# A change to a kernel

A Trainium2 kernel in raw Bass. Each change is traced through the code before it is run; then its result is given, and at the end why.

## The inputs

From the reference program:

~~~python
D_MODEL = 1024
BATCH = 1
SEQ = 2048
DEPTH = 1
SSD_HEAD_DIM = 64
SSD_HEADS = D_MODEL // SSD_HEAD_DIM
D_SSD = SSD_HEADS * SSD_HEAD_DIM
SSD_GROUPS = 2
SSD_HEADS_PER_GROUP = SSD_HEADS // SSD_GROUPS
D_STATE = 128
SSD_CONV = 4
SSD_CHUNK = 128
CONV_DIM = D_SSD + 2 * SSD_GROUPS * D_STATE
GM_HEAD_DIM = 128
GM_HEADS = D_MODEL // GM_HEAD_DIM
D_GM = GM_HEADS * GM_HEAD_DIM
GM_CHUNK = 128
D_MIX = D_SSD + D_GM
N_IN = D_SSD + CONV_DIM + SSD_HEADS + 2 * D_GM
D_FF = ((8 * D_MODEL // 3 + 255) // 256) * 256
FF_CONV = 3
N_MOD = 6
EPS = 1e-6
kernel_name = "hybrid_ssd_gmlp_convffn_adaln"
_drawn_inputs = setup_inputs
def setup_inputs(seed: int = 0) -> dict:
    key = jax.random.key(seed)
    ks = jax.random.split(key, 24)
    f32 = jnp.float32
    L = DEPTH
    nrm = lambda k, shape, sc: jax.random.normal(k, shape, f32) * sc
    gain = lambda k, shape: 1.0 + 0.1 * jax.random.normal(k, shape, f32)
    dt0 = jnp.exp(jax.random.uniform(ks[9], (L, SSD_HEADS), f32, math.log(1e-3), math.log(1e-1)))
    return {
        "x": nrm(ks[0], (BATCH, SEQ, D_MODEL), 1.0),
        "c": nrm(ks[1], (BATCH, D_MODEL), 1.0),
        "ada_w": nrm(ks[2], (L, D_MODEL, N_MOD * D_MODEL), 0.5 * D_MODEL ** -0.5),
        "ada_b": nrm(ks[3], (L, N_MOD * D_MODEL), 0.01),
        "norm1_g": gain(ks[4], (L, D_MODEL)),
        "norm2_g": gain(ks[5], (L, D_MODEL)),
        "w_in": nrm(ks[6], (L, D_MODEL, N_IN), D_MODEL ** -0.5),
        "ssd_conv_w": nrm(ks[7], (L, SSD_CONV, CONV_DIM), SSD_CONV ** -0.5),
        "ssd_conv_b": nrm(ks[8], (L, CONV_DIM), 0.01),
        "ssd_dt_bias": dt0 + jnp.log(-jnp.expm1(-dt0)),
        "ssd_a_log": jnp.log(jax.random.uniform(ks[10], (L, SSD_HEADS), f32, 1.0, 16.0)),
        "ssd_d": gain(ks[11], (L, SSD_HEADS)),
        "ssd_norm_g": gain(ks[12], (L, D_SSD)),
        "gm_vnorm_g": gain(ks[13], (L, D_GM)),
        "gm_ws": nrm(ks[14], (L, GM_HEADS, GM_CHUNK, GM_CHUNK), GM_CHUNK ** -0.5),
        "gm_bs": gain(ks[15], (L, GM_HEADS, GM_CHUNK)),
        "gm_out_g": gain(ks[16], (L, D_GM)),
        "w_out": nrm(ks[17], (L, D_MIX, D_MODEL), D_MIX ** -0.5),
        "ff_up": nrm(ks[18], (L, D_MODEL, 2 * D_FF), D_MODEL ** -0.5),
        "ff_conv_w": nrm(ks[19], (L, FF_CONV, D_FF), FF_CONV ** -0.5),
        "ff_conv_b": nrm(ks[20], (L, D_FF), 0.01),
        "ff_down": nrm(ks[21], (L, D_FF, D_MODEL), D_FF ** -0.5),
        "final_g": gain(ks[22], (D_MODEL,)),
    }
def setup_inputs(seed=0):
    import zlib
    import numpy as np
    out = dict(_drawn_inputs(seed))
    spreads = {}
    factors = {'ada_b': 4.204,
     'ssd_conv_b': 8.0,
     'ssd_d': 3.812,
     'ssd_norm_g': 2.809,
     'gm_vnorm_g': 4.716,
     'gm_bs': 3.466,
     'gm_out_g': 2.724,
     'ff_conv_b': 37.749}
    for name, (base, spread) in spreads.items():
        noise = np.random.default_rng([zlib.crc32(name.encode()), seed]).standard_normal(out[name].shape)
        drawn = base * np.exp(spread * noise) if base else spread * noise
        out[name] = __import__('jax').numpy.asarray(drawn.astype(out[name].dtype))
    for name, factor in factors.items():
        out[name] = (out[name] * factor).astype(out[name].dtype)
    return out
~~~

## The kernel

This version passes the check below. Parts that the changes do not touch are left out, as marked.

~~~python
import concourse.bass as bass
from concourse import mybir
from contextlib import ExitStack
def hybrid_decoder_trunk(nc, x, c, ada_w, ada_b, norm1_g, norm2_g, w_in, ssd_conv_w, ssd_conv_b, ssd_dt_bias,
                         ssd_a_log, ssd_d, ssd_norm_g, gm_vnorm_g, gm_ws, gm_bs, gm_out_g, w_out, ff_up,
                         ff_conv_w, ff_conv_b, ff_down, final_g, out):
    F32, F32R, I32 = mybir.dt.float32, mybir.dt.float32r, mybir.dt.int32
    ALU, ACT = mybir.AluOpType, mybir.ActivationFunctionType
    P, W = 128, 512
    _, SEQ, D = x.shape
    BT = W
    NB, NT = SEQ // BT, BT // P
    KD = D // P
    NH = ssd_d.shape[1]
# ... lines 15 to 17 left out
    KX = CONV // P
    GH = gm_ws.shape[1]
    DFF = ff_down.shape[1]
    KF = DFF // P
# ... lines 22 to 25 left out
    XBC, UV, Z, OUT = 0, 3 * KD, 7 * KD, 9 * KD
    MU = 13 * KD
    G_UV, G_Z, G_OUT, GROUPS = 3, 7, 9, 11
    S_Z, S_OUT = 3, 5
    STAGED = 28
    CONVS = KX
    RING, LEAD, LAST = 4, 3, 2
    assert MU % RING == 0 and XBC % RING == UV % RING == Z % RING == OUT % RING == 0
    P1, P2, P6, P7, P4, P5, P3 = range(7)
    KH, QN, KG = KD // 2, KF // 2, KF // 2
    assert QN == KG == 11 and KH == 4
    UP_ORDER = [(0, P1), (0, P2), (1, P1), (1, P2)]
    UP_ORDER += [(q, p) for q in (0, 1) for p in (P6, P7, P4, P5, P3)]
    UP_ORDER += [(q, p) for q in range(2, QN) for p in range(7)]
    NUP = len(UP_ORDER)
# ... lines 41 to 43 left out
    ND = 7 * KG
# ... lines 45 to 47 left out
    def mix0(b):
        return b * MU + (b // 2) * FU
# ... lines 50 to 53 left out
    with ctx:
        place = [nc.sbuf_base + 31 & ~31]
        def fixed(name, shape, dt, at=None):
# ... lines 57 to 59 left out
            if at is None:
                at = place[0]
# ... lines 62 to 66 left out
        x2, x2_at = fixed("x2", [P, NT, D], F32)
# ... lines 68 to 70 left out
        KB = 1024
# ... lines 72 to 86 left out
        dex, _ = fixed("dex", [P, 2, NH], F32, r_at + 78 * KB + 512)
        y_sb, _ = fixed("y_sb", [P, NT, D], F32, r_at + 80 * KB)
# ... lines 89 to 95 stand in the diff
        acsT, _ = fixed("acsT", [NH, BT], F32, xn_at)
# ... lines 97 to 109 left out
        xn23, _ = fixed("xn23", [P, 2, D], F32, s_at)
        acc, acc_at = fixed("acc", [P, 2, W], F32)
        vg_bc, _ = fixed("vg_bc", [P, D], F32, acc_at)
        g_bc, g_at = fixed("g_bc", [P, D], F32)
# ... lines 114 to 124 left out
        for n, at in enumerate((s_at, r_at + 32 * KB)):
# ... lines 126 to 143 left out
        state, st_at = fixed("state", [P, D], F32)
        wsT, _ = fixed("wsT", [P, GH, P], F32)
        ident, _ = fixed("ident", [P, P], F32)
        tri, _ = fixed("tri", [P, P], F32)
        wdt, _ = fixed("wdt", [P, 2 * KD * NH + P - 2 * NH], F32R)
        wdt_parts = wdt[:, 0:2 * KD * NH].rearrange("p (k g n) -> p k g n", k=KD, g=2)
        R_CONVW, R_CONVB = 0, 4 * KX
        R_SN, R_GO, R_N1, R_N2 = 5 * KX, 5 * KX + KD, 5 * KX + 2 * KD, 5 * KX + 3 * KD
        ROWS_A = 5 * KX + 4 * KD
        R_FW, R_FB, R_BS, R_AB = 0, 3 * KF, 4 * KF, 4 * KF + GH
        ROWS_B = 4 * KF + GH + 4 * KD
        assert ROWS_A <= P and ROWS_B <= P
        col_a, _ = fixed("col_a", [P, ROWS_A], F32)
        col_b, _ = fixed("col_b", [P, ROWS_B], F32)
        C_SH1, C_SC1, C_SH2, C_SC2 = 0, KD, 2 * KD, 3 * KD
        mod_c, _ = fixed("mod_c", [P, 4 * KD], F32)
        halo_x, _ = fixed("halo_x", [P, KX, 3], F32)
        halo_f, _ = fixed("halo_f", [P, KF, 2], F32)
        small, _ = fixed("small", [P, 3, NH], F32)
        stats, _ = fixed("stats", [P, 2, 6], F32)
        stats2, _ = fixed("stats2", [P, NT, 2, 6], F32)
        fstats, _ = fixed("fstats", [P, 2, NT, 2, 6], F32)
        mv, _ = fixed("mv", [P, 8, 2], F32)
# ... lines 167 to 169 left out
        c_act, _ = fixed("c_act", [P, KD], F32)
        zeros, _ = fixed("zeros", [NH, P], F32, xn_at + 6 * KB)
        assert place[0] <= nc.sbuf_usable_end, (place[0], nc.sbuf_usable_end)
        rows_a, _ = fixed("rows_a", [P, P], F32, st_at)
        rows_b, _ = fixed("rows_b", [P, P], F32, st_at + 512)
        wdt_raw, _ = fixed("wdt_raw", [P, KD, NH], F32, st_at + KB)
        c_rows, _ = fixed("c_rows", [KD, P], F32, st_at + 1536)
        ws_raw, _ = fixed("ws_raw", [P, GH, P], F32, g_at)
        mod_sum, _ = fixed("mod_sum", [P, 4, D], F32, x2_at)
        assert MODS == 6 * D
        mpair = [ctx.enter_context(nc.psum_tensor(f"main{i}", [P, 2, W], F32)) for i in range(2)]
        pair = [ctx.enter_context(nc.psum_tensor(f"pair{i}", [P, 2, W], F32)) for i in range(2)]
        sets = mpair + pair
        main = [mpair[i // 2][:, i % 2, :] for i in range(4)]
        aux = [pair[i // 2][:, i % 2, :] for i in range(4)]
# ... lines 185 to 198 left out
        w_used = sem("w_used")
        bank_done = sem("bank_done")
        evacuated = sem("evacuated")
        stage_used = sem("stage_used")
        conv_done = sem("conv_done")
        silu_done = sem("silu_done")
        x_in = sem("x_in")
# ... lines 206 to 208 left out
        h_hi_ok, h_lo_ok = sem("h_hi_ok"), sem("h_lo_ok")
# ... lines 210 to 226 left out
        const_ok, rows_in, small_in, pro_dma = sem("const_ok"), sem("rows_in"), sem("small_in"), sem("pro_dma")
        ada_in = [sem(f"ada_in{i}") for i in range(ADA_RING)]
        ada_summed, gate_mm = sem("ada_summed"), sem("gate_mm")
        h_full_ok = sem("h_full_ok")
        gate_ok, gate_stored = sem("gate_ok"), sem("gate_stored")
        c_in, c_tr = sem("c_in"), sem("c_tr")
        col_tr, col_ok, cact_ok, ws_tr, ws_ok, mod_col = (sem(n) for n in (
            "col_tr", "col_ok", "cact_ok", "ws_tr", "ws_ok", "mod_col"))
        wdt_h, a_exp = sem("wdt_h"), sem("a_exp")
        ready = sem("ready")
        pe_past = sem("pe_past")
        dve_step = sem("dve_step")
# ... lines 239 to 262 left out
        y20_ok = sem("y20_ok")
# ... lines 264 to 270 stand in the diff
            return len([o for o in range(t) if t_set(o) == t_set(t)])
# ... lines 272 to 289 left out
        def _(sp):
# ... lines 291 to 303 left out
            def load_mixer(b, n, src):
# ... lines 305 to 308 left out
                else:
                    if b == 1 and n < RING:
                        store_split(MU - RING + n)
                        sp.wait_ge(hl_st[n], 16 * (MU // RING))
                    if b == 2 and n < RING:
                        sp.wait_ge(w_lo_ok, split_no(mix0(b) - RING + n) + 1 + RING)
                    sp.wait_ge(w_used, mix0(b) + n + 1)
# ... lines 316 to 318 left out
                load_mixer(b, n, rows(w_in, k)[:, COL_XBC + j * W:COL_XBC + (j + 1) * W])
# ... lines 320 to 329 stand in the diff
                xbc_unit(0, n)
            sp.dma_start(wdt_raw[:], w_in[0, :, COL_DT:COL_U].rearrange("(k p) n -> p k n", p=P)).then_inc(small_in, 16)
            for n, src in enumerate((ssd_a_log, ssd_d, ssd_dt_bias)):
                sp.dma_start(small[:, n, :], src.broadcast_to([P, NH])).then_inc(small_in, 16)
            for i in range(KD, ADA_RING):
                ada_load(i)
            for i in range(ADA_RING, 2 * KD):
                xbc_unit(0, i - ADA_RING + RING)
# ... lines 338 to 346 stand in the diff
            def k_pair(dst):
# ... lines 348 to 367 left out
            def store_x2(b, t):
                sp.wait_ge(stage_used, (b + 1) * STAGED + 4)
                sp.wait_ge(xn2_ok, 2 * b + 2)
                sp.wait_ge(xn_act_ok, 2 * b + 2)
                sp.dma_start(x2_d[b, t], x2[:, t, :]).then_inc(x2_st, 16)
            def store_y(s, half, t):
# ... lines 374 to 381 stand in the diff
                    sp.dma_start(h2_d[:, k * BT:(k + 2) * BT], raw1[:, k:k + 2, :].rearrange("p k t -> p (k t)")
# ... lines 383 to 387 left out
                if b < 2:
                    for t, at in zip(T_OF[b], T_AT[b]):
                        if n == at + 4:
                            t_store(t)
                        if n == at:
# ... lines 393 to 408 stand in the diff
                    if n == x2_at_unit:
# ... lines 410 to 416 left out
                        if b >= 2:
# ... lines 418 to 424 stand in the diff
                    t = n - OUT - 7
                    if t == 0:
                        sp.wait_ge(gm_tr, b * KD + KD)
                    sp.dma_start(xnew[:, t, :], xv[b + 1, t]).then_inc(x_in, 16)
# ... lines 429 to 544 left out
        def _(pool):
# ... lines 546 to 553 left out
            def low(g):
                pool.wait_ge(w_hi_ok, split_no(g) + 1)
                pool.wait_ge(w_used, g + 1)
                if RING <= g < MU:
                    pool.wait_ge(hl_st[g % RING], 16 * (g // RING))
                nc.gpsimd.tensor_tensor(w_lo[:, g % RING, :], w_raw[:, g % RING, :], w_hi[:, g % RING, :].bitcast(F32),
                                        ALU.subtract).then_inc(w_lo_ok, 1)
            def t_step(t, step):
# ... lines 562 to 566 left out
                dst, one, other, how = ((b12, b22, b12, ALU.subtract), (b11, b12, b11, ALU.add),
                                        (b21, b11, b21, ALU.subtract), (b22, b22, b11, ALU.subtract))[step]
# ... lines 569 to 577 stand in the diff
                low(n)
# ... lines 579 to 581 left out
            def final_step(s, step):
                half, c, i = ((0, 0, 0), (0, 0, 1), (1, 0, 0), (1, 0, 1), (1, 1, 0), (1, 1, 1))[step]
                cols = slice(c * W, (c + 1) * W)
# ... lines 585 to 618 left out
        @block.scalar
# ... lines 620 to 627 stand in the diff
                              (R_GO, KD, gm_out_g[0].rearrange("(j p) -> j p", p=P)),
                              (R_N1, KD, norm1_g[0].rearrange("(j p) -> j p", p=P)),
                              (R_N2, KD, norm2_g[0].rearrange("(j p) -> j p", p=P))):
                act.dma_start(rows_a[r:r + n, :], src).then_inc(rows_in, 16)
# ... lines 632 to 667 left out
            def xn2_last(b):
                act.wait_ge(rstd_ok, b + 1)
                for c in (slice(0, W), slice(W, D)):
                    nc.scalar.activation(xn2[:, NT - 1, c], x2[:, NT - 1, c], ACT.Copy, scale=rstd[:, NT - 1:NT]
# ... lines 672 to 687 stand in the diff
            nc.scalar.activation(wdt_parts[:, :, 0, :], wdt_raw[:], ACT.Copy).then_inc(wdt_h, 1)
            def mixer(b):
                def bank_ready(G, last, i):
                    if i < 3:
                        act.wait_ge(bank_done, b * (3 * GROUPS) + (3 * G + i + 1))
                    else:
                        act.wait_ge(w_used, mix0(b) + last + 1 + RING)
# ... lines 695 to 702 left out
                def tap(kx):
                    act.wait_ge(evacuated, b * (4 * GROUPS) + kx + 5)
                    act.wait_ge(silu_done, b * CONVS + kx + 1)
                    nc.scalar.activation(acc[:, kx % 2, :], stage[:, kx % 4, HALO:], ACT.Identity,
                                         bias=col_a[:, R_CONVB + kx:R_CONVB + kx + 1],
                                         scale=col_a[:, R_CONVW + 3 * KX + kx:R_CONVW + 3 * KX + kx + 1]).then_inc(tap_x, 1)
                at = LEAD if b else KD
                for j in range(3):
                    for n in range(at, (j + 1) * KD + LEAD):
# ... lines 712 to 722 stand in the diff
                            act.dma_start(acs_d[b * NT:(b + 1) * NT].rearrange("c h l -> h c l"),
# ... lines 724 to 742 left out
                    at = (j + 1) * KD + LEAD + 4
                if b == 2:
                    act.wait_ge(y_stored, 16 * 2 * NT)
                for cc in range(NT):
                    n0, n1 = UV + cc * KD, UV + (cc + 1) * KD
                    at = max(at, n0 + LEAD)
# ... lines 749 to 794 left out
            def ffn(s):
# ... lines 796 to 832 left out
                def a_high(j):
                    p, k = j // KG, j % KG
                    src = {P1: g11, P2: g12, P6: None, P7: g11, P4: g22, P5: g21, P3: g12}[p]
                    src = s_tmp[:, k % 3, :] if src is None else src[:, k, :]
                    if p in (P1, P2, P4):
                        n = g_piece({P1: 0, P2: 1, P4: 3}[p], k)
                        act.wait_ge(g_ld[n % G_RING], g_full(s, n))
                    else:
                        act.wait_ge({P6: s2_ok, P7: s3_ok, P5: s1_ok, P3: s4_ok}[p], s * KG + k + 1)
                    if j >= RING:
                        act.wait_ge(w_used, f0 + DOWN + (j - RING) + 1 + RING)
                    elif j >= 2:
                        product_done(AT[(QN - 1, P7)])
                    elif s == 0:
                        act.wait_ge(t_st[1], 64 * (t_before(T_OF[2][-1]) + 1))
                    nc.scalar.activation(a_hi[j % RING][:], src, ACT.Copy).then_inc(a_hi_ok, 1)
                for n, (q, p) in enumerate(UP_ORDER):
# ... lines 850 to 872 left out
                        taps(q, 0)
# ... lines 874 to 887 stand in the diff
                        act.wait_ge(g_st, 32 * (s * QN + QN))
# ... lines 889 to 909 left out
        def _(dve):
            steps = [0]
            def link(ins):
                steps[0] += 1
                ins.then_inc(dve_step, 1)
                dve.wait_ge(dve_step, steps[0])
# ... lines 916 to 941 left out
            def h_lows(q, ks, banks, full_at):
                for k in ks:
                    dve.wait_ge(h_hi_ok, q * KD + (k + 1))
                    link(V.tensor_scalar(full_at[k % 2], banks[k % 4], mod_c[:, C_SC1 + k:C_SC1 + k + 1],
                                         mod_c[:, C_SH1 + k:C_SH1 + k + 1], ALU.mult, ALU.add))
                    V.tensor_tensor(h_lo[:, k, :], full_at[k % 2], h_hi[:, k, :].bitcast(F32),
                                    ALU.subtract).then_inc(h_lo_ok, 1)
# ... lines 949 to 956 left out
            def norm_x(p, tiles):
                for t in range(NT):
                    norm_stats(p, t, tiles[t])
                norm_scale(tiles)
            def ada_sum(i):
                first, k = 2 * (i // KD), i % KD
# ... lines 963 to 970 stand in the diff
                    V.tensor_scalar(dst, piece, c_act[:, k:k + 1], None, ALU.mult).then_inc(ada_summed, 1)
            def gate_sum(m):
# ... lines 973 to 979 stand in the diff
                    V.tensor_scalar(mod_sum[:, g, :], mod_sum[:, 2 + g, :], c_act[:, k:k + 1], None, ALU.mult
                                    ).then_inc(ada_summed, 1)
# ... lines 982 to 1018 stand in the diff
                fresh()
# ... lines 1020 to 1023 left out
                def dt_copy():
                    dve.wait_ge(dt_mm, b + 1)
                    V.tensor_copy(dtT[:], aux[3][0:2 * NH, :]).then_inc(dtT_ok, 1)
# ... lines 1027 to 1051 left out
                def scan():
# ... lines 1053 to 1055 left out
                    for t in range(NT):
                        s = slice(t * P, (t + 1) * P)
                        last = V.tensor_tensor_scan(acsT[:, s], daT[:, s], zeros[:], 0.0, ALU.add, ALU.add)
                    last.then_inc(acs_ok, 1)
                def acs_copy():
                    dve.wait_ge(acs_tr, b + 1)
                    V.tensor_copy(acs_t[:], aux[3][:, 0:NT * NH].rearrange("p (t h) -> p t h", h=NH)
# ... lines 1063 to 1069 stand in the diff
                if b:
                    dt_first()
# ... lines 1072 to 1084 left out
                def full(G, i):
                    dve.wait_ge(evacuated, b * (4 * GROUPS) + (4 * G + i + 5))
                for j in range(3):
                    for i in range(4):
                        kx = 4 * j + i
                        full(j, i)
                        conv(b * CONVS + (kx + 1), i, 4, halo_x[:, kx, :],
# ... lines 1092 to 1103 stand in the diff
                                            tri[:].unsqueeze(1).broadcast_to([P, 4, P]), ALU.mult).then_inc(ws_ok, 1)
                    if b and j == 0:
# ... lines 1106 to 1223 left out
                def residual_left():
# ... lines 1225 to 1228 left out
                    dve.wait_ge(stage_used, b * STAGED + (4 * (S_OUT + 1) + 4))
                    for t in range(NT):
                        V.bn_stats(stats2[:, t, 0, :], x2[:, t, 0:W])
                def residual_right():
                    def take(t):
                        if t < 3:
                            dve.wait_ge(bank_done, b * (3 * GROUPS) + (3 * (G_OUT + 1) + t + 1))
# ... lines 1236 to 1246 stand in the diff
                        link(V.bn_stats(stats2[:, t, 1, :], x2[:, t, W:D]))
# ... lines 1248 to 1266 stand in the diff
                residual_right()
                rms_rstd(NT, rstd_ok)
                dve.wait_ge(rstd_ok, b + 1)
                for c in (slice(0, W), slice(W, D)):
                    for t in range(NT - 1):
                        last = V.tensor_scalar(xn2[:, t, c], x2[:, t, c], rstd[:, t:t + 1], None, ALU.mult)
# ... lines 1273 to 1280 left out
            def low(s, j):
                p, k = j // KG, j % KG
                full_a = s_tmp[:, k % 3, :] if p == P6 else {P1: g11, P2: g12, P7: g11, P4: g22, P5: g21, P3: g12}[p][:, k, :]
                dve.wait_ge(a_hi_ok, s * ND + j + 1)
                V.tensor_tensor(a_lo[j % RING][:], full_a, a_hi[j % RING][:].bitcast(F32), ALU.subtract).then_inc(a_lo_ok, 1)
            def up(s):
# ... lines 1287 to 1350 left out
                for n, (q, p) in enumerate(UP_ORDER):
# ... lines 1352 to 1371 left out
                        op_low(s, P3, a12, range(2))
# ... lines 1373 to 1378 stand in the diff
                    if p == P7:
# ... lines 1380 to 1382 left out
            def down(s):
# ... lines 1384 to 1403 left out
                def collect(p):
# ... lines 1405 to 1409 left out
                    banks = (mpair, pair)[p % 2]
                    for turn in range(2 if p == P5 else 1):
                        for i in range(2):
# ... lines 1413 to 1417 left out
                            elif p == P7:
                                V.tensor_tensor(f, a, banks[i][:], ALU.add).then_inc(d_add, 1)
                            elif p == P4:
                                V.tensor_tensor(c21, f, banks[i][:], ALU.subtract).then_inc(d_add, 1)
                            elif p == P5 and turn == 0:
                                V.tensor_tensor(f, f, banks[i][:], ALU.add).then_inc(d_add, 1)
                            else:
                                V.tensor_tensor(a, a, banks[i][:], ALU.add).then_inc(d_add, 1)
                for j in range(ND):
# ... lines 1427 to 1433 stand in the diff
                    if k == 3 and p > P2:
# ... lines 1435 to 1463 left out
            def add_y(s, half, c):
                dve.wait_ge((fin_in, fin2_in)[half], 16 * NT * (s + 1))
                cols = slice(c * W, (c + 1) * W)
# ... lines 1467 to 1527 left out
        def _(pe):
            T = nc.tensor
# ... lines 1530 to 1538 stand in the diff
                        pe.wait_ge(h_lo_ok, q * KD + (k - 3))
                    for t in range(NT):
                        last = T.transpose(banks[k % 4][:, t * P:(t + 1) * P], tiles[t][:, k * P:(k + 1) * P], ident[:])
# ... lines 1542 to 1559 stand in the diff
                else:
                    pe.wait_ge(w_lo_ok, n + 1 + RING)
            def unit(b, n, G_at, first, last, mms):
                weights_in(b, n)
                for i in range(4):
                    if first:
                        pe.wait_ge(evacuated, G_at + (i + 1))
# ... lines 1567 to 1589 left out
            def mixer(b):
                def run(n, G, k, K, mms):
                    unit(b, n, b * (4 * GROUPS) + 4 * G, k == 0, k == K - 1, mms)
                def bank_by_bank(n0, K, ops):
                    for i in range(4):
                        for k in range(K - LAST, K):
# ... lines 1596 to 1599 left out
                            if i == 3:
                                ins.then_inc(w_used, 1)
                            elif k == K - 1:
                                ins.then_inc(bank_done, 1)
                if b:
                    pe.wait_ge(h_lo_ok, KD * (b + 1))
                for j in range(3):
                    for k in range(KD):
                        if b == 0 and j == 0:
# ... lines 1609 to 1621 stand in the diff
                                for p, a in enumerate((h_hi, h_lo)):
# ... lines 1623 to 1629 stand in the diff
                                last = T.transpose(aux[3][:, 2 * t * NH:2 * (t + 1) * NH], dtT[:, t * P:(t + 1) * P],
# ... lines 1631 to 1650 stand in the diff
                                last = T.transpose(aux[3][:, t * NH:(t + 1) * NH], acsT[:, t * P:(t + 1) * P],
                                                   ident[0:NH, 0:NH])
                            last.then_inc(acs_tr, 1)
                def chunk_scores(cc):
# ... lines 1655 to 1661 stand in the diff
                        pe.wait_ge(yd_used, b * NT + cc)
                    for k in range(KD):
                        T.transpose(aux[k // 4][:, (k % 4) * P:(k % 4 + 1) * P], xT[:, k, ts], ident[:])
                    for g in range(2):
                        T.transpose(aux[2][:, g * P:(g + 1) * P], bcT[:, g, ts], ident[:])
# ... lines 1667 to 1752 left out
                for j in range(2):
                    for k in range(2 * KD - (LAST if j and b % 2 else 0)):
# ... lines 1755 to 1758 left out
                        run(OUT + j * 2 * KD + k, G_OUT + j, k, 2 * KD, out_ops(k))
                        if j == 0 and k == 6:
# ... lines 1761 to 1769 stand in the diff
                        if b % 2 == 0 and j == 1 and k in (1, 7):
# ... lines 1771 to 1774 left out
                            h_transpose(b + 1, range(4) if k == 1 else range(4, KD), [xnew[:, t, :] for t in range(NT)], aux)
                if b % 2:
                    bank_by_bank(OUT + 2 * KD, 2 * KD, out_ops)
            def ffn(s):
# ... lines 1779 to 1794 left out
                for n, (q, p) in enumerate(UP_ORDER):
                    got = sets[UP_SET[n]]
                    set_free(n)
                    for kk in range(2):
# ... lines 1799 to 1804 left out
                        for i in range(2):
                            cols = slice(i * P, (i + 1) * P)
# ... lines 1807 to 1887 left out
~~~

## The check

Each version is built for the chip and then run in the instruction-level simulator with its race detector on. The run must end, and the outputs must be finite and agree with the reference within bounds. A version can fail by a data race, a semaphore race, a deadlock, NaN or inf, wrong values, a read of memory that it has not written, or a refusal by the build. The simulator fills memory that was never written with NaN and refuses most reads of bytes that still belong to an earlier tile.

## Change 1, to the kernel above

~~~diff
--- before.py
+++ after.py
@@ -89,7 +89,7 @@
         xnew, _ = fixed("xnew", [P, NT, D], F32, r_at + 32 * KB)
         raw0, _ = fixed("raw0", [P, KD, BT], F32, r_at)
         raw1, _ = fixed("raw1", [P, KD, BT], F32, r_at + 80 * KB + 32)
-        ADA_RING, ADA_FIRST, HF0 = 12, 4, 4
+        ADA_RING, ADA_FIRST, HF0, ADA_PE = 12, 4, 2, 2
         ada_t, _ = fixed("ada_t", [P, ADA_RING, 2 * D], F32, r_at)
         gate_rows, _ = fixed("gate_rows", [1, 2 * D], F32, r_at + 80 * KB)
         xn01, xn_at = fixed("xn01", [P, 2, D], F32)
@@ -264,7 +264,7 @@
         tap_x, xr_ok, r1_ok, fg_mul, d_bank = sem("tap_x"), sem("xr_ok"), sem("r1_ok"), sem("fg_mul"), sem("d_bank")
         GATE_AT = (20, 34, 42, 50, 58, 68, 78, 84)
         T_OF = (range(0), range(0, 20), range(20, 33))
-        T_AT = ((), [16 + 16 * i // 5 for i in range(20)], [18 + 19 * i // 2 for i in range(13)])
+        T_AT = ((), [7 + 4 * i for i in range(20)], [18 + 19 * i // 2 for i in range(13)])
         def t_set(t):
             return t % 2 if t < T_OF[2][0] else 1
         def t_before(t):
@@ -320,10 +320,12 @@
             def ada_load(i):
                 part, k = (0, 3)[i // KD], i % KD
                 if i >= ADA_RING:
-                    sp.wait_ge(ada_summed, i - ADA_RING + 1)
+                    sp.wait_ge(mod_col, 1)
                 sp.dma_start(ada_t[:, (i + ADA_FIRST) % ADA_RING, :],
                              ada_w[0, k * P:(k + 1) * P, part * D:(part + 2) * D]).then_inc(ada_in[i % ADA_RING], 16)
             sp.dma_start(c_rows[:], c[0].rearrange("(k p) -> k p", p=P)).then_inc(c_in, 16)
+            for t in range(NT):
+                sp.dma_start(xn01[:, t, :] if t < 2 else xn23[:, t - 2, :], x[0, t * P:(t + 1) * P, :]).then_inc(x_in, 16)
             for i in range(KD):
                 ada_load(i)
             for n in range(RING):
@@ -338,9 +340,9 @@
                 ada_load(i)
             sp.dma_start(ws_raw[:], gm_ws[0].rearrange("h t s -> t h s")).then_inc(pro_dma, 16)
             def gate_load(m):
-                sp.wait_ge(mod_col, 2)
+                sp.wait_ge(mod_col, 3)
                 if m >= 2:
-                    sp.wait_ge(ada_summed, 2 * KD + m - 1)
+                    sp.wait_ge(ada_summed, 2 * KD - ADA_PE + m - 1)
                 part, k = 2 + 3 * (m % 2), m // 2
                 sp.dma_start(mod_sum[:, 2 + m % 2, :], ada_w[0, k * P:(k + 1) * P, part * D:(part + 1) * D]
                              ).then_inc(ada_in[m % 2], 16)
@@ -374,8 +376,8 @@
                 sp.wait_ge(y2_ok if half else y20_ok, s * NT + t + 1)
                 sp.dma_start(ov[2 * s + half, t], x_half[half][:, t, :]).then_inc(y_stored, 16)
             def beside(b, n):
-                if b % 2 and 11 <= n < 11 + NT:
-                    store_x2(b - 1, n - 11)
+                if b % 2 and 3 <= n < 3 + NT:
+                    store_x2(b - 1, n - 3)
                 if b % 2 and 19 <= n < 19 + KH:
                     k = 2 * (n - 19)
                     sp.wait_ge(t2_ev, (b - 1) * KD + k + 2)
@@ -393,16 +395,16 @@
                             if t == T_OF[b][0]:
                                 sp.wait_ge(x2_st, 16 * NT * b)
                             t_load(t)
-                x2_at_unit = OUT + (17 if b else 21)
+                x2_at_unit = OUT + 17
                 if b == 0 and n in GATE_AT:
                     for m in (2 * GATE_AT.index(n), 2 * GATE_AT.index(n) + 1):
                         gate_load(m)
-                if b == 0 and n == OUT + 14:
+                if b == 0 and n == OUT + 12:
                     sp.wait_ge(y_tr, KD)
                     for g in range(2):
                         sp.dma_start(gate_rows[0:1, g * D:(g + 1) * D], ada_b[:, (2 + 3 * g) * D:(3 + 3 * g) * D]
                                      ).then_inc(pro_dma, 16)
-                if b == 0 and n == OUT + 24:
+                if b == 0 and n == OUT + 20:
                     sp.wait_ge(gate_ok, 4)
                     sp.dma_start(gate_d.rearrange("g d -> (g d)").unsqueeze(0), gate_rows[0:1, :]).then_inc(gate_stored, 16)
                 if x2_at_unit <= n < x2_at_unit + NT:
@@ -418,7 +420,7 @@
                             sp.wait_ge(y_stored, 16 * 2 * NT)
                     t = n - x2_at_unit
                     sp.dma_start(x2[:, t, :], xv[b, t]).then_inc(x2_in, 16)
-                if n == OUT + (17 + NT if b else 27):
+                if n == OUT + (17 + NT if b else 23):
                     sp.wait_ge(gate_stored, 16)
                     sp.dma_start(g_bc[:], gate_d[0:1, :].broadcast_to([P, D])).then_inc(x2_in, 16)
                 if b % 2 == 0 and OUT + 7 <= n < OUT + 7 + NT:
@@ -569,9 +571,9 @@
                 nc.gpsimd.tensor_tensor(dst, one, other, how).then_inc(t_add, 1)
             for n in range(RING):
                 low(n)
-            for k in range(HF0):
+            for k in range(2, 2 + HF0):
                 pool.wait_ge(h_hi_ok, k + 1)
-                pool.wait_ge(h_full_ok, k + 1)
+                pool.wait_ge(h_full_ok, k - 1)
                 nc.gpsimd.tensor_tensor(h_lo[:, k, :], acc[:, k % 2, :], h_hi[:, k, :].bitcast(F32),
                                         ALU.subtract).then_inc(h_lo_ok, 1)
             for n in range(RING, MU):
@@ -620,8 +622,6 @@
         def _(act):
             act.wait_ge(c_tr, 1)
             nc.scalar.activation(c_act[:], aux[1][:, 0:KD], ACT.Silu).then_inc(cact_ok, 1)
-            for t in range(NT):
-                act.dma_start(xn01[:, t, :] if t < 2 else xn23[:, t - 2, :], x[0, t * P:(t + 1) * P, :]).then_inc(x_in, 16)
             for r, n, src in ((R_CONVW, 4 * KX, ssd_conv_w[0].rearrange("k (j p) -> (k j) p", p=P)),
                               (R_CONVB, KX, ssd_conv_b[0].rearrange("(j p) -> j p", p=P)),
                               (R_SN, KD, ssd_norm_g[0].rearrange("(j p) -> j p", p=P)),
@@ -672,16 +672,14 @@
                                          ).then_inc(xn_act_ok, 1)
             for n in range(RING):
                 split(n)
-            act.wait_ge(ready, 1)
-            act.sem_inc(evacuated, 4)
             for k in range(KD):
+                act.wait_ge(ready, 1 + k // 4)
                 h_tiles(0, (k,), C_SC1, C_SH1, aux)
-                if k < HF0:
-                    if k >= 2:
-                        act.wait_ge(h_lo_ok, k - 1)
+                if 2 <= k < 2 + HF0:
+                    act.wait_ge(h_lo_ok, 2)
                     nc.scalar.activation(acc[:, k % 2, :], aux[k % 4], ACT.Identity, bias=mod_c[:, C_SH1 + k:C_SH1 + k + 1],
                                          scale=mod_c[:, C_SC1 + k:C_SC1 + k + 1]).then_inc(h_full_ok, 1)
-                else:
+                if k >= 4:
                     split(k)
             act.wait_ge(small_in, 64)
             nc.scalar.activation(small[:, 0, :], small[:, 0, :], ACT.Exp).then_inc(a_exp, 1)
@@ -712,11 +710,11 @@
                         split(mix0(b) + n)
                         if b % 2 and n == 7:
                             xn2_last(b - 1)
-                        if n == (9 if b else KD + LEAD + 4):
+                        if n == (9 if b else 2 * KD + LEAD - 1):
                             act.wait_ge(dt_biased, b + 1)
                             nc.scalar.activation(dt_e[:], dt_e[:], ACT.Exp, scale=-1.0).then_inc(dt_soft, 1)
                         if b % 2 and n == 10:
-                            act.wait_ge(ready, 2)
+                            act.wait_ge(ready, 3)
                             raw_tiles(b - 1, range(3), aux[0:3])
                         if j == 2 and n == 2 * KD + 7:
                             act.wait_ge(acs_ok, b + 1)
@@ -874,14 +872,17 @@
                     if p == P5:
                         fsilu(q, 0)
                         taps(q, 1)
-                    if n == NUP - 1:
+                    if n == NUP - 2:
                         a_high(0)
                         a_high(1)
+                    if n == NUP - 1:
+                        a_high(2)
+                        a_high(3)
                 fsilu(QN - 1, 1)
                 for j in range(ND):
                     p, k = j // KG, j % KG
                     split(f0 + DOWN + j + LEAD)
-                    if j + 2 < ND:
+                    if 4 <= j + 2 < ND:
                         a_high(j + 2)
                     if (p, k) == (P2, 3):
                         act.wait_ge(w_used, f0 + DOWN + KG + RING)
@@ -963,8 +964,8 @@
                 piece = ada_t[:, (i + ADA_FIRST) % ADA_RING, :]
                 dst = mod_sum[:, first:first + 2, :].rearrange("p m d -> p (m d)")
                 dve.wait_ge(ada_in[i % ADA_RING], 16 * (i // ADA_RING + 1))
-                if k:
-                    dve.wait_ge(ada_summed, i)
+                if i not in (ADA_PE, KD):
+                    dve.wait_ge(ada_summed, i - ADA_PE)
                     V.scalar_tensor_tensor(out=dst, in0=piece, scalar=c_act[:, k:k + 1], in1=dst,
                                            op0=ALU.mult, op1=ALU.add).then_inc(ada_summed, 1)
                 else:
@@ -973,7 +974,7 @@
                 g, k = m % 2, m // 2
                 dve.wait_ge(ada_in[g], 32 + 16 * (k + 1))
                 if k:
-                    dve.wait_ge(ada_summed, 2 * KD + m - 1)
+                    dve.wait_ge(ada_summed, 2 * KD - ADA_PE + m - 1)
                     V.scalar_tensor_tensor(out=mod_sum[:, g, :], in0=mod_sum[:, 2 + g, :], scalar=c_act[:, k:k + 1],
                                            in1=mod_sum[:, g, :], op0=ALU.mult, op1=ALU.add).then_inc(ada_summed, 1)
                 else:
@@ -982,37 +983,44 @@
             def gate_sums(pair_no):
                 gate_sum(2 * pair_no)
                 gate_sum(2 * pair_no + 1)
-            def mod_columns(n, bank, gain_at):
-                dve.wait_ge(mod_col, n + 1)
-                cols = mod_c[:, 2 * n * KD:(2 * n + 2) * KD]
-                link(V.tensor_tensor(cols, bank[:, 0:2 * KD], col_b[:, R_AB + 2 * n * KD:R_AB + (2 * n + 2) * KD], ALU.add))
-                V.scalar_tensor_tensor(out=cols[:, KD:], in0=cols[:, KD:], scalar=1.0, in1=col_a[:, gain_at:gain_at + KD],
-                                       op0=ALU.add, op1=ALU.mult).then_inc(ready, 1)
-                dve.wait_ge(ready, n + 1)
+            def mod_columns(n, ks, banks, gain_at, done):
+                dve.wait_ge(mod_col, done)
+                def part(tile, at):
+                    return tile[:, at:at + 2 * KD].rearrange("p (m k) -> p m k", m=2)[:, :, ks]
+                cols = part(mod_c, 2 * n * KD)
+                link(V.tensor_tensor(cols, part(banks[0], 0), part(col_b, R_AB + 2 * n * KD), ALU.add))
+                for bank in banks[1:]:
+                    link(V.tensor_tensor(cols, cols, part(bank, 0), ALU.add))
+                V.scalar_tensor_tensor(out=cols[:, 1, :], in0=cols[:, 1, :], scalar=1.0,
+                                       in1=col_a[:, gain_at:gain_at + KD][:, ks], op0=ALU.add, op1=ALU.mult).then_inc(ready, 1)
+                dve.wait_ge(ready, done)
             V.memset(halo_x[:], 0.0)
             V.memset(halo_f[:], 0.0)
             dve.wait_ge(cact_ok, 1)
-            for i in range(3):
-                ada_sum(i)
             for t in range(NT):
                 norm_stats(0, t, (xn01[:, 0, :], xn01[:, 1, :], xn23[:, 0, :], xn23[:, 1, :])[t])
             rms_rstd(NT, xr_ok)
-            for i in range(3, KD):
+            for i in range(ADA_PE, KD):
                 ada_sum(i)
             dve.wait_ge(col_ok, 2)
-            mod_columns(0, main[3], R_N1)
+            for half in range(2):
+                mod_columns(0, slice(4 * half, 4 * half + 4), (main[3], main[2]), R_N1, 1 + half)
+            dve.sem_inc(evacuated, 4)
+            full_at = [acc[:, 0, :], acc[:, 1, :]]
+            h_lows(0, (0, 1), aux, full_at)
             for i in range(KD, 2 * KD):
                 ada_sum(i)
                 k = i - KD + 3
-                if HF0 <= k < KD:
+                if 4 <= k < KD:
                     dve.wait_ge(h_lo_ok, k)
-                    h_lows(0, (k,), aux, [acc[:, 0, :], acc[:, 1, :]])
-            dve.wait_ge(wdt_h, 1)
-            V.memset(wdt[:, 2 * KD * NH:].bitcast(F32), 0.0)
-            link(V.tensor_tensor(wdt_parts[:, :, 1, :], wdt_raw[:], wdt_parts[:, :, 0, :].bitcast(F32), ALU.subtract))
-            V.memset(state[:], 0.0).then_inc(wdt_h, 1)
-            dve.wait_ge(a_exp, 1)
-            link(V.tensor_scalar(small[:, 0, :], small[:, 0, :], -1.0, None, ALU.mult))
+                    h_lows(0, (k,), aux, full_at)
+                if i == KD + 5:
+                    dve.wait_ge(wdt_h, 1)
+                    V.memset(wdt[:, 2 * KD * NH:].bitcast(F32), 0.0)
+                    link(V.tensor_tensor(wdt_parts[:, :, 1, :], wdt_raw[:], wdt_parts[:, :, 0, :].bitcast(F32), ALU.subtract))
+                    V.memset(state[:], 0.0).then_inc(wdt_h, 1)
+                    dve.wait_ge(a_exp, 1)
+                    link(V.tensor_scalar(small[:, 0, :], small[:, 0, :], -1.0, None, ALU.mult))
             dve.wait_ge(h_tr, KD)
             dve.sem_inc(stage_used, 4)
             def mixer(b):
@@ -1063,7 +1071,8 @@
                                   ).then_inc(acs_t_ok, 1)
                 if b == 2:
                     finish_stats()
-                dt_copy()
+                if b:
+                    dt_copy()
                 if b == 2:
                     finish_chain()
                     finish_scale(1, y2_ok)
@@ -1092,12 +1101,13 @@
                              lambda tap: col_a[:, R_CONVW + tap * KX + kx:R_CONVW + tap * KX + kx + 1], kx % 2)
                         V.tensor_copy(halo_x[:, kx, :], stage[:, i, W:]).then_inc(stage_used, 1)
                     if b == 0 and j == 0:
+                        dt_copy()
                         dt_first()
                         dt_rest()
                         scan()
                     if b == 0 and j == 1:
                         acs_copy()
-                        mod_columns(1, aux[0], R_N2)
+                        mod_columns(1, slice(0, KD), (aux[0],), R_N2, 3)
                         for g in range(2):
                             dve.wait_ge(ws_tr, g + 1)
                             V.tensor_tensor(wsT[:, 4 * g:4 * g + 4, :], aux[1 + g].rearrange("p (h n) -> p h n", h=4),
@@ -1236,11 +1246,22 @@
                         else:
                             dve.wait_ge(w_used, mix0(b) + MU + RING)
                         V.tensor_tensor(stage[:, t, HALO:], main[t], g_bc[:, W:D], ALU.mult).then_inc(evacuated, 1)
-                    for t in range(0 if b % 2 else NT):
+                    if b % 2:
+                        for t in range(NT):
+                            if t < 3:
+                                dve.wait_ge(bank_done, b * (3 * GROUPS) + (3 * (G_OUT + 1) + t + 1))
+                            else:
+                                dve.wait_ge(w_used, mix0(b) + MU + RING)
+                            link(V.tensor_tensor(main[t], main[t], g_bc[:, W:D], ALU.mult))
+                            V.tensor_tensor(x2[:, t, W:D], x2[:, t, W:D], main[t], ALU.add).then_inc(evacuated, 1)
+                            full(G_OUT + 1, t)
+                            link(V.bn_stats(stats2[:, t, 1, :], x2[:, t, W:D]))
+                            V.bn_aggr(mv[:, t, :], stats2[:, t, :, :]).then_inc(stage_used, 1)
+                        dve.wait_ge(stage_used, (b + 1) * STAGED + 4)
+                        return
+                    for t in range(NT):
                         take(t)
                     for t in range(NT):
-                        if b % 2:
-                            take(t)
                         full(G_OUT + 1, t)
                         add_half(t, slice(W, D))
                         dve.wait_ge(stage_used, b * STAGED + (4 * (S_OUT + 1) + t + 5))
@@ -1248,19 +1269,18 @@
                         link(V.bn_aggr(mv[:, t, :], stats2[:, t, :, :]))
                 if b == 0:
                     gate_sums(7)
+                if b % 2 == 0:
+                    norm_x(b + 1, [xnew[:, t, :] for t in range(NT)])
+                if b == 0:
                     dve.wait_ge(pro_dma, 48)
                     for m in range(4):
                         dve.wait_ge(gate_mm, m + 1)
                         row = gate_rows[0:1, m * W:(m + 1) * W]
                         V.tensor_tensor(row, aux[m][0:1, :], row, ALU.add).then_inc(gate_ok, 1)
-                if b % 2 == 0:
-                    norm_x(b + 1, [xnew[:, t, :] for t in range(NT)])
-                if b == 0:
-                    h_lows(1, range(4), aux, [acc[:, 0, :], acc[:, 1, :]])
                 dve.wait_ge(x2_in, 16 * (NT + 1) * (b + 1))
                 residual_left()
                 if b % 2 == 0:
-                    h_lows(b + 1, range(0 if b else 4, KD), aux, [acc[:, 0, :], acc[:, 1, :]])
+                    h_lows(b + 1, range(KD), aux, [acc[:, 0, :], acc[:, 1, :]])
                 else:
                     for p in (P1, P2):
                         op_low(b // 2, p, raw0[:, KH * p:KH * p + KH, :], range(2))
@@ -1373,6 +1393,8 @@
                     if n == NUP - 2:
                         low(s, 0)
                         low(s, 1)
+                        low(s, 2)
+                        low(s, 3)
                     for old in range(QN):
                         if n == (AT[(old, P3)] + 2 if old < QN - 1 else AT[(old, P3)]):
                             gate(old)
@@ -1427,7 +1449,7 @@
                     p, k = j // KG, j % KG
                     if j + 2 < ND and (j + 2) // KG == P6:
                         sums(P6, (j + 2) % KG)
-                    if j >= 2:
+                    if j >= 4:
                         low(s, j)
                     if p in (P2, P7):
                         sums(p, k)
@@ -1530,9 +1552,6 @@
             pe.wait_ge(const_ok, 4)
             pe.wait_ge(c_in, 16)
             T.transpose(aux[1][:, 0:KD], c_rows[:], ident[0:KD, 0:KD]).then_inc(c_tr, 1)
-            pe.wait_ge(rows_in, 176)
-            T.transpose(aux[0][:, 0:ROWS_A], rows_a[0:ROWS_A, :], ident[0:ROWS_A, 0:ROWS_A]).then_inc(col_tr, 1)
-            T.transpose(aux[0][:, P:P + ROWS_B], rows_b[0:ROWS_B, :], ident[0:ROWS_B, 0:ROWS_B]).then_inc(col_tr, 1)
             def h_transpose(q, ks, tiles, banks, by_low=True):
                 for k in ks:
                     if k >= 4 and by_low:
@@ -1542,18 +1561,32 @@
                     last.then_inc(h_tr, 1)
             xn = [xn01[:, 0, :], xn01[:, 1, :], xn23[:, 0, :], xn23[:, 1, :]]
             ones = tri[:, P - 1:P]
-            def mod_column(n, bank):
+            def mod_column(n, ks, bank):
+                for k in ks:
+                    for part in range(2):
+                        m = part * KD + k
+                        last = T.matmul(bank[:, m:m + 1], mod_sum[:, 2 * n + part, k * P:(k + 1) * P], ones,
+                                        start=True, stop=True)
+                last.then_inc(mod_col, 1)
+            def mod_direct(bank):
+                for k in range(ADA_PE):
+                    pe.wait_ge(ada_in[k], 16)
                 for m in range(2 * KD):
-                    last = T.matmul(bank[:, m:m + 1], mod_sum[:, 2 * n + m // KD, (m % KD) * P:(m % KD + 1) * P], ones,
-                                    start=True, stop=True)
-                last.then_inc(mod_col, 1)
+                    for k in range(ADA_PE):
+                        T.matmul(bank[:, m:m + 1], ada_t[:, (k + ADA_FIRST) % ADA_RING, m * P:(m + 1) * P], c_act[:, k:k + 1],
+                                 start=k == 0, stop=k == ADA_PE - 1)
             pe.sem_inc(w_used, RING)
             pe.wait_ge(cact_ok, 1)
+            mod_direct(main[2])
+            pe.wait_ge(rows_in, 176)
+            T.transpose(aux[0][:, 0:ROWS_A], rows_a[0:ROWS_A, :], ident[0:ROWS_A, 0:ROWS_A]).then_inc(col_tr, 1)
+            T.transpose(aux[0][:, P:P + ROWS_B], rows_b[0:ROWS_B, :], ident[0:ROWS_B, 0:ROWS_B]).then_inc(col_tr, 1)
             pe.wait_ge(col_ok, 2)
             pe.wait_ge(xn_ok, NT)
             h_transpose(0, range(4), xn, aux)
-            pe.wait_ge(ada_summed, KD)
-            mod_column(0, main[3])
+            pe.wait_ge(ada_summed, KD - ADA_PE)
+            mod_column(0, range(4), main[3])
+            mod_column(0, range(4, KD), main[3])
             def weights_in(b, n):
                 if b:
                     pe.wait_ge(hl_in[n % RING], hl_full(b, n))
@@ -1609,13 +1642,12 @@
                             pe.wait_ge(h_lo_ok, k + 1)
                         run(j * KD + k, j, k, KD, channels_out(k, k % RING))
                         if b == 0 and j == 0 and k < 4:
-                            pe.wait_ge(h_full_ok, k + 1)
                             h_transpose(0, (k + 4,), xn, aux, False)
                         if b % 2 and j == 0 and k in (6, 7):
                             raw_transpose(b - 1, range(3 * (k - 6), 3 * (k - 5)), aux[0:3])
                         if b % 2 and j == 1 and k == 0:
                             raw_transpose(b - 1, range(6, KD), aux[0:3])
-                        if (j, k) == ((0, 1) if b else (0, KD - 1)):
+                        if (j, k) == ((0, 1) if b else (1, 2)):
                             if b == 0:
                                 pe.wait_ge(wdt_h, 2)
                             for kk in range(KD):
@@ -1623,7 +1655,7 @@
                                     last = T.matmul(aux[3], wdt[:, 2 * kk * NH:2 * kk * NH + P], a[:, kk, :],
                                                     start=kk == 0 and p == 0, stop=kk == KD - 1 and p == 1)
                             last.then_inc(dt_mm, 1)
-                        if (j, k) == ((0, 5) if b else (1, 1)):
+                        if (j, k) == ((0, 5) if b else (1, 6)):
                             pe.wait_ge(dtT_ok, b + 1)
                             pe.sem_inc(pe_past, 1)
                             for t in range(NT):
@@ -1631,20 +1663,20 @@
                                                    ident[0:2 * NH, 0:2 * NH])
                             last.then_inc(dt_tr, 1)
                         if b == 0 and (j, k) == (1, 4):
-                            pe.wait_ge(ada_summed, 2 * KD)
-                            mod_column(1, aux[0])
+                            pe.wait_ge(ada_summed, 2 * KD - ADA_PE)
+                            mod_column(1, range(KD), aux[0])
                         if b == 0 and (j, k) == (2, 4):
                             pe.wait_ge(pro_dma, 16)
                             for h in range(GH):
                                 last = T.transpose(aux[1 + h // 4][:, (h % 4) * P:(h % 4 + 1) * P], ws_raw[:, h, :], ident[:])
                                 if h % 4 == 3:
                                     last.then_inc(ws_tr, 1)
-                        if (j, k) == ((1, 1) if b else (2, 0)):
+                        if (j, k) == ((1, 1) if b else (2, 1)):
                             pe.wait_ge(da_ok, b + 1)
                             for t in range(NT):
                                 last = T.transpose(aux[3][0:NH, t * P:(t + 1) * P], da_t[:, t, :], ident[:])
                             last.then_inc(da_tr, 1)
-                        if (j, k) == ((1, 6) if b else (2, 2)):
+                        if (j, k) == ((1, 6) if b else (2, 3)):
                             pe.wait_ge(acs_ok, b + 1)
                             pe.sem_inc(pe_past, 1)
                             for t in range(NT):
@@ -1655,7 +1687,7 @@
                     ts = slice(cc * P, (cc + 1) * P)
                     if cc == 0:
                         pe.wait_ge(silu_done, b * CONVS + (KX + 2))
-                        pe.wait_ge(ready, 2)
+                        pe.wait_ge(ready, 3)
                         pe.wait_ge(ws_ok, 2)
                     else:
                         pe.wait_ge(state_ok, b * NT + cc)
@@ -1761,9 +1793,9 @@
                             y_transpose(range(4))
                         if j == 0 and k == 7:
                             y_transpose(range(4, KD))
-                        if b == 0 and j == 1 and k == 0:
+                        if b == 0 and j == 0 and k == 11:
                             pe.wait_ge(y_lo_ok, KD)
-                            pe.wait_ge(ada_summed, 4 * KD)
+                            pe.wait_ge(ada_summed, 4 * KD - ADA_PE)
                             for m in range(4):
                                 T.matmul(aux[m][0:1, :], ones, mod_sum[:, m // 2, (m % 2) * W:(m % 2 + 1) * W],
                                          start=True, stop=True).then_inc(gate_mm, 1)
~~~

### Trace

1. The hunks in order.
- `HF0` becomes 2 and `ADA_PE` = 2 is new.
- `T_AT[1]` is 7+4i.
- `ada_load` waits on `mod_col` instead of `ada_summed`, and the x loads move from ACT to SP.
- `gate_load` counts shift.
- `store_x2` moves to n = 3..6, and the x2, gate-row, gate-store and `g_bc` units move earlier.
- Pool takes h_lo for k = 2, 3.
- ACT: `ready` is waited for in two halves, and `split`, the dt exp, `raw_tiles` and `a_high(2..3)` change.
- DVE: `ada_sum` starts at 2. `mod_columns` runs in halves over `main[3]` and `main[2]`. `evacuated` += 4 moves to DVE, and `h_lows(0,(0,1))`, the wdt work and `dt_copy` change place.
- DVE: `residual_right` has an in-PSUM form for odd b, `norm_x` precedes the gate adds, and `low(2..3)` is earlier.
- PE: `mod_direct(main[2])` is new, `mod_column` runs in halves in `main[3]`, the row transposes come later, the dt units move, and the gate matmuls move to j=0, k=11.

2. Ada ring. Loads 12..15 use slots 4..7, the slots of loads 0..3. Loads 0 and 1 are read by `mod_direct`, loads 2 and 3 by `ada_sum`. `mod_col` ≥ 1 comes from a matmul issued after `mod_direct` and after `pe.wait_ge(ada_summed, KD - ADA_PE)` = 6. The Trainium skill's TensorE page states that matmuls complete in program order, so all four slots are free.

3. Ada counts. i = 2..7 gives 6, and i = 8..15 gives 14. i = 3 waits for 1, i = 9 for 7, i = 15 for 13. Gate sum m brings the count to 15+m, so `gate_load(2)` waits for 15, which is gate sum 0. The last total is 30 = 4*8-2. `mod_sum[2:4]` is overwritten only after `mod_col` 3, which is `mod_column(1)`. The counts agree.

4. `mod_direct` shapes. For m = 0..15, a [128,128] F32 stationary and a [128,1] moving operand write one column of `main[2]`. Each group of two matmuls ends before the next start, so clearing the bank's bits loses nothing. `c_act` is covered by `cact_ok`. DVE adds `main[2]` after `mod_col`, which is later on PE. This is sound.

5. `mod_column` in halves. PE issues `mod_column(0, range(4), main[3])` and directly after it `mod_column(0, range(4, KD), main[3])`. The first call writes columns 0..3 and 8..11, and its last matmul raises `mod_col` to 1. The second writes columns 4..7 and 12..15 of the same 2 KiB bank on all 128 partitions and raises it to 2. Does anything hold the second call until DVE has read the first half?
DVE runs `mod_columns(0, slice(0, 4), (main[3], main[2]), R_N1, 1)`: `dve.wait_ge(mod_col, 1)`, then `V.tensor_tensor(cols, part(banks[0], 0), ...)`, a read of `main[3]`. `ready` = 1 follows. Between the two PE calls there is no wait on `ready` or on anything else. So the DVE read of `main[3]` is unordered with eight PE writes into `main[3]`.
The bytes differ, but the bank and all four quadrants are shared. The Trainium skill's PSUM page calls a TensorE write beside a VectorE access in one bank and quadrant a collision, disjoint columns included. The old code had one `mod_col` increment after all 16 columns, so the bank was quiet when read. This suspicion stays open on every schedule.

6. `evacuated` and `ready`. DVE adds 4 to `evacuated` only after `dve.wait_ge(ready, 2)`, so unit 0 may then overwrite the main banks. ACT waits for 1 for k = 0..3 and 2 for k = 4..7. Chunk scores and `raw_tiles` use 3. These match.

7. h_lo in batch 0. DVE does k = 0, 1 (counts 1, 2). ACT waits for 2, then fills `acc[0]` and `acc[1]`, and Pool gives 3 and 4 with `h_full_ok` 1 and 2. At i = 9 DVE waits for 4 and does k = 4; at i = 12 it does k = 7. On PE the `h_full_ok` wait is gone. Before transposing k+4 into `aux[k]`, unit k has waited for `h_lo_ok` k+1, which follows both readers of that bank. This closes.

8. dt chain. `dt_mm` comes after unit (1,2) and needs `wdt_h` 2, given at i = 13. `dt_tr` comes after (1,6), unit 14. ACT's exp at n = 18 follows a split needing unit 14. `da_ok` is wanted at (2,1), after DVE has finished conv j = 0, and `acs_ok` at (2,3). No cycle appears.

9. Gate adds. PE writes `aux[0..3]` after j=0, k=11, and h transposes of b+1 into `aux` come after j=1, k=1. DVE now performs `norm_x` before it reads `aux[m]` for `gate_ok`; earlier, `norm_x` came after those reads. A transpose wait on the norm alone would no longer cover them. The waits just before that `h_transpose` are left out, so this stays a possible second conflict.

10. Reordered h_lows. PE at j=1, k=7 needs `h_lo_ok` from DVE, which first needs `g_bc`. That load is issued at unit OUT+23, already run by PE at that point, so no cycle shows.

11. Odd `residual_right`. `main[t]` is multiplied in place, F32, with one PSUM input per instruction, linked, then added to x2 with `evacuated` raised. `stage_used` gets four increments and is waited for. Values and order hold.

12. Stores of x2 at n = 3..6 precede the first t load at n = 7, which waits for `x2_st`. `a_high(2..3)` and `low(2..3)` keep ascending counts. DVE now waits at NUP-2 for `a_hi_ok` raised in ACT's trip NUP-1, whose earlier waits are left out.

13. Weighing. The `main[3]` overlap of step 5 is in the prologue, is printed in full and has no ordering edge. Steps 9 and 12 are only possible faults and come later. The forecast is a PSUM bank conflict between PE's second-half columns and DVE's first-half read. The remaining doubt is whether byte-disjoint columns are reported.

Verdict before the run: it fails with a data race (chance of passing: 17 in 100).

### Result

The version failed with a data race.

~~~text
PsumBankConflict: PSUM bank conflict (core 0): DVE READ(main1) and the earlier PE WRITE(main1) both use PSUM bank 3, partitions 0-31, and nothing orders them: the earlier instruction is PE instruction #67 and engine DVE is only synchronized with PE instructions through #59.
Prior Instruction I-13916 :  PE Matmult out=[dt.float32@main1_set+527:[[1024, 128], [1, 1]]] in=[dt.float32@tri_149_set+127:[[128, 128], [1, 1]], dt.float32@mod_sum_171_set+1920:[[4096, 128], [1, 128]]] start_tensor_calc=True stop_tensor_calc=True tile_size=(128, 128) tile_position=(0, 0)  update:S[mod_col]++1
Current Instruction I-9074 : DVE TensorTensor wait:S[mod_col]>=1 out=[dt.float32@mod_c_153_set:[[32, 128], [8, 2], [1, 4]]] in=[dt.float32@main1_set+512:[[1024, 128], [8, 2], [1, 4]], dt.float32@col_b_152_set+96:[[128, 128], [8, 2], [1, 4]]] op=AluOpType.add  update:S[dve_step]++1
~~~

## Trying a fix

Step 5 found this: PE #60 to #67 are the second half's eight writes to `main1` bank 3, #67 at column 15, while `mod_col` ≥ 1 covers only #59. That half needs another bank, free `main[1]`. Step 9's `aux` reads likewise need a `gate_ok` wait.

~~~diff
--- before.py
+++ after.py
@@ -1004,6 +1004,6 @@
                 ada_sum(i)
             dve.wait_ge(col_ok, 2)
-            for half in range(2):
-                mod_columns(0, slice(4 * half, 4 * half + 4), (main[3], main[2]), R_N1, 1 + half)
+            for half, bank in enumerate((main[3], main[1])):
+                mod_columns(0, slice(4 * half, 4 * half + 4), (bank, main[2]), R_N1, 1 + half)
             dve.sem_inc(evacuated, 4)
             full_at = [acc[:, 0, :], acc[:, 1, :]]
@@ -1587,5 +1587,5 @@
             pe.wait_ge(ada_summed, KD - ADA_PE)
             mod_column(0, range(4), main[3])
-            mod_column(0, range(4, KD), main[3])
+            mod_column(0, range(4, KD), main[1])
             def weights_in(b, n):
                 if b:
@@ -1805,4 +1805,6 @@
                             if k == 1:
                                 pe.wait_ge(xn_ok, NT * (b + 2))
+                            if b == 0:
+                                pe.wait_ge(gate_ok, 4)
                             h_transpose(b + 1, range(4) if k == 1 else range(4, KD), [xnew[:, t, :] for t in range(NT)], aux)
                 if b % 2:
~~~

DVE's first read touches banks 3 and 2 while PE writes bank 1, and unit 0 still waits for `evacuated`, raised after `ready` 2. The counts stay. The `gate_ok` wait needs only DMAs issued by unit OUT+12 and matmuls after OUT+11, so PE at OUT+17 should not deadlock. Left-out waits around the moved loads and the FFN tail may still hide a second fault; passing is more likely than not. Chance of passing: 77 in 100.

The patched version passed the check.

The pass confirms that moving the second half to `main[1]` cures the fault and keeps DVE's early start; the patched version was not run on a chip. "Step 9's `aux` reads likewise need a `gate_ok` wait" is a guess at left-out lines: the patch prints two of the four lines before that `h_transpose`, the `xn_ok` wait, and that wait does not cover the reads, but the other two are not printed and may already order them. The wait was not tested alone, so its need is not proven.

## Why change 1 failed

The deciding rule is in both the message and the Trainium skill's PSUM page: conflict goes by bank and quadrant, not by address. Before the change, one `mod_col` increment after all 16 columns, with unit 0's wait for `evacuated`, kept PE out of the bank while DVE read it.

On a chip (not run) nothing prevents the overlap in the failing version. By the same page, accesses that coincide end with an error status and mostly wrong read data, so the scale and shift columns could be wrong.

The trace in hindsight. The forecast of the trace was right, and step 5 decided it by the real cause. The pass of the patched version, which leaves `low(2..3)` at NUP-2 alone, settles step 12's doubt for the simulator. It does not settle whether step 9 was a fault of change 1 (gate adds after `norm_x`), because the patch added a `gate_ok` wait there. The failure message settles step 13's doubt about byte-disjoint columns: the checker reports them.

To carry over. When one completion signal for a PSUM bank is split into two so that a reader can start early, check that the writes still to come go to another bank or quadrant, or wait until that read is done, since disjoint columns do not separate two engines.
